# Gated recurrent block and expert-choice mixture of experts with final norm

A Trainium2 kernel in raw Bass, and a series of changes to it. Each change is traced through the code, then its result is given.

The kernel is one block of five engine programs that are ordered by explicit semaphores. A first phase computes the modulation, the gated recurrence and the branch projections. A router then sets the positions from which `choose` builds one selection matrix `S` per expert. In the expert loop of 8 passes, each with two experts of six feed-forward chunks, the tensor engine gathers tokens, multiplies by streamed weights, transposes the activations and accumulates the down product. The vector engine empties the PSUM banks, apart from the rows of banks 0 and 1 that the scalar engine reads, scales the down product into `o_pair`, copies the transposes of `G` into `GT`, and adds each `combine` from banks 6 and 7 to `x`. Several semaphores are raised before the loop by memsets, so that thresholds reaching back to earlier uses hold on the first pass.

## The inputs

The reference program's inputs, by name, type and shape:

~~~text
x_prompt: float32 [1, 128, 1024]
x_sample: float32 [1, 256, 1024]
state_rglru: float32 [1, 1, 2, 1024]
c: float32 [1, 1024]
c_ctx: float32 [1024]
w_ada: float32 [1, 1024, 6144]
b_ada: float32 [1, 6144]
norm1_g: float32 [1, 1024]
norm2_g: float32 [1, 1024]
w_in: float32 [1, 1024, 6144]
v_norm_g: float32 [1, 1024]
w_spatial: float32 [1, 8, 128, 128]
b_spatial: float32 [1, 8, 128]
conv_w: float32 [1, 4, 1024]
conv_b: float32 [1, 1024]
rg_w_a: float32 [1, 2, 8, 128, 128]
rg_b_a: float32 [1, 2, 1024]
rg_w_x: float32 [1, 2, 8, 128, 128]
rg_b_x: float32 [1, 2, 1024]
rg_lambda: float32 [1, 2, 1024]
w_br_a: float32 [1, 1024, 1024]
w_br_b: float32 [1, 1024, 1024]
w_out: float32 [1, 1024, 1024]
w_router: float32 [1, 1024, 16]
w_gate_e: float32 [1, 16, 1024, 2816]
w_up_e: float32 [1, 16, 1024, 2816]
w_down_e: float32 [1, 16, 2816, 1024]
final_norm_g: float32 [1024]
~~~

## The kernel

This version passes the check below. Parts that the changes do not touch are left out, as marked.

~~~python
from contextlib import ExitStack
import concourse.bass as bass
from concourse import mybir
D = 1024
P = 128
KT = D // P
TILES = 3
NCTX, NLAT = 128, 256
NTOK = NCTX + NLAT
GRID_W = 64
NE = 16
PAIRS = NE // 2
D_FF = 2816
UW = 512
FCH = [(f, min(UW, D_FF - f)) for f in range(0, D_FF, UW)]
NJ = len(FCH)
CAP_CTX, CAP_LAT = 2 * NCTX // NE, 2 * NLAT // NE
SL = 32
RG_C = 8.0
EPS = 1e-6
CONV_W = 4
SLOTS = 9
SLOT_F = KT * UW
# ... lines 24 to 30 left out
NCOLS = _at
ADA_FIRST = [2, 3, 0, 1]
ADA_LATER = [4, 5, 6, 7, 8, 9, 10, 11]
PHASE_UNITS = ([("ada", u) for u in ADA_FIRST] + [("in", 4), ("in", 5), ("rg", 0), ("in", 6), ("in", 7),
# ... lines 35 to 37 left out
NPH = len(PHASE_UNITS)
UNIT_AT = {u: n for n, u in enumerate(PHASE_UNITS)}
ADA_AT = {u: n for n, u in enumerate(ADA_FIRST + ADA_LATER)}
WIDE_BANKS = 5
WIDE, _EVAC = {}, []
def _groups(name, n, engines):
    WIDE[name] = len(_EVAC)
    _EVAC.extend(engines[i % len(engines)] for i in range(n))
# ... lines 46 to 59 left out
def emptied_by(engine, n):
    return sum(e == engine for e in _EVAC[:n])
PAIR_UNITS = []
# ... lines 63 to 68 left out
UPP = len(PAIR_UNITS)
assert UPP % SLOTS == 0
PAIR_AT = {u: n for n, u in enumerate(PAIR_UNITS)}
SLOT_ORDER = [0, 8, 5, 3, 4, 6, 7, 1, 2]
PH_LOADS = [sum(PH_SLOT0 + n % PH_SLOTS == s for n in range(NPH)) for s in range(SLOTS)]
def build(nc, x_prompt, x_sample, emb, cols, w_ada, b_ada, w_in, w_spatial_t, b_spatial, rg_w, w_br_a,
          w_br_b, w_out, w_router, w_gate, w_up, w_down, final_norm_g, y_prompt, y_sample, new_state):
    F32, I32 = mybir.dt.float32, mybir.dt.int32
    ALU, ACT, AX = mybir.AluOpType, mybir.ActivationFunctionType, mybir.AxisListType
    ctx = ExitStack()
    with ctx:
        def sb(name, shape, dt=F32):
            return ctx.enter_context(nc.sbuf_tensor(name, shape, dt))
        def sem(name):
            return ctx.enter_context(nc.semaphore(name))
# ... lines 84 to 87 left out
        col = sb("col", [P, NCOLS])
        ident = sb("ident", [P, P])
        c32 = sb("c32", [P, KT, 32])
        selb = sb("selb", [P, 2, P])
# ... lines 92 to 96 left out
        negsp = sb("negsp", [P, 2, KT])
        lam = sb("lam", [P, 4, 2 * KT])
        ss = sb("ss", [P, 4, 2 * TILES])
        rstd = sb("rstd", [P, 4, TILES])
        half = sb("half", [P, 1])
        tiny = sb("tiny", [P, 1])
        ns = sb("ns", [P, 2, KT])
        wr = sb("wr", [P, KT, NE])
        iota_i = sb("iota_i", [P, SL], I32)
        iota = sb("iota", [P, SL])
        posm = sb("posm", [P, TILES, NE + 1])
        aff = sb("aff", [P, TILES, NE])
        smax = sb("smax", [P, 3, TILES])
        def part(tensor, at, n):
            return tensor[:, at:at + n]
        def chan(at):
            return part(ring, at, KT * NTOK).rearrange("p (k t) -> p k t", k=KT)
# ... lines 114 to 130 left out
        def slot(s):
            return part(ring, s * SLOT_F, SLOT_F)
        def by_rows(s, width):
            return part(ring, s * SLOT_F, KT * width).rearrange("p (k n) -> p k n", k=KT)
        def by_ff(s, tiles):
            return part(ring, s * SLOT_F, tiles * D).rearrange("p (t n) -> p t n", t=tiles)
        HB = 2 * NTOK
        rbuf = [part(work, n * HB, HB).rearrange("p (d t) -> p d t", d=2) for n in range(2)]
        gibuf = [part(work, (2 + n) * HB, HB).rearrange("p (d t) -> p d t", d=2) for n in range(2)]
        qb, ab, om, hs = (part(work, (4 + n) * HB, HB).rearrange("p (d t) -> p d t", d=2) for n in range(4))
        junk_x = part(work, 4 * HB, D)
        tmpo = part(work, 4 * HB, 2 * UW).rearrange("p (b n) -> p b n", b=2)
# ... lines 143 to 152 left out
        xgT = [part(work, UW * (1 + n), UW).rearrange("p (k s) -> p k s", k=KT) for n in range(2)]
        sgact = [part(work, UW * (3 + n), UW) for n in range(2)]
        actT = [part(work, 2560 + 256 * n, 256).rearrange("p (f s) -> p f s", f=4) for n in range(2)]
        o_pair = part(work, 3072, D)
        GT = part(work, 4096, 2 * P).rearrange("p (b t) -> p b t", b=2)
        S = [part(work, 5120 + 96 * n, 96).rearrange("p (t s) -> p t s", t=TILES) for n in range(2)]
        G = part(work, 5312, 192).rearrange("p (b e s) -> p b e s", b=3, e=2)
        ns_t = work[0:2 * KT, 5504:5504 + P]
        bank = [ctx.enter_context(nc.psum_tensor(f"bank{n}", [P, 512], F32)) for n in range(8)]
# ... lines 162 to 178 left out
        aff_ready, aff_mm, pos_ready, pos_mm = (sem(n) for n in ("aff_ready", "aff_mm", "pos_ready", "pos_mm"))
        s_ready, gather_mm, xg_ready, xgt_mm, xgt_ready = (sem(n) for n in ("s_ready", "gather_mm", "xg_ready", "xgt_mm", "xgt_ready"))
        xgt_scaled = sem("xgt_scaled")
        gu_mm, silu_done, act_done, actt_mm, actt_ready = (sem(n) for n in ("gu_mm", "silu_done", "act_done", "actt_mm", "actt_ready"))
        down_mm, o_ready, g_ready, gt_mm, gt_ready = (sem(n) for n in ("down_mm", "o_ready", "g_ready", "gt_mm", "gt_ready"))
        comb_mm, comb_added, y_ready = sem("comb_mm"), sem("comb_added"), sem("y_ready")
        def vcol(name, *shape):
            at, n = COLS[name]
            v = col[:, at:at + n]
            if len(shape) == 2:
                v = v.rearrange("p (a b) -> p a b", a=shape[0])
            return v
        cw, cb = vcol("conv_w", CONV_W, KT), vcol("conv_b")
        st0 = vcol("state", 2, KT)
        def phase_slot(n):
            return PH_SLOT0 + n % PH_SLOTS
        def expert_loads(i, u):
            s = SLOT_ORDER[u % SLOTS]
            return s, 16 * (PH_LOADS[s] + u // SLOTS + 1) + i * (16 * (UPP // SLOTS))
        def phase_used(n):
            kind, u = PHASE_UNITS[n]
            if kind == "ada":
                return ada_mm, ADA_AT[u] + 1
            if kind == "rg":
                return wide_mm, WIDE[f"rg{KT - 1}"] + 4
            if kind == "in" and u in (6, 7):
                return wide_mm, WIDE[f"gr{4 * (u - 6) + 3}"] + 1
            name = {4: "xr", 5: "xr", 2: "v", 3: "v", 0: "u", 1: "u", 8: "glA", 9: "glA", 10: "glB", 11: "glB"}[u] \
                if kind == "in" else kind
            return wide_mm, WIDE[name] + (TILES if name in ("v", "out") else KT // 2) * (u % 2 + 1)
        def pair_used(i, u):
            p, kind, j = PAIR_UNITS[u]
            return (down_mm, i * (2 * NJ) + (NJ * p + j + 3)) if kind == "down" else (gu_mm, i * (2 * NJ) + (NJ * p + j + 1))
        def outs_before(q):
            return sum(2 if u // 2 == 2 else 1 for u in (ADA_FIRST + ADA_LATER)[:q])
        def comb_bank(c):
            return bank[6 + c % 2]
        SETS = ((0, 0, NCTX), (1, NCTX, NTOK))
        block = ctx.enter_context(nc.Block())
        @block.sync
        def _(sp):
            sources = {
                "ada": w_ada, "in": w_in, "br_a": w_br_a, "br_b": w_br_b, "out": w_out}
            for n, (kind, u) in enumerate(PHASE_UNITS):
                if n >= PH_SLOTS:
                    sp.wait_ge(*phase_used(n - PH_SLOTS))
# ... lines 225 to 230 left out
            def load(i, u, e):
                _, kind, j = PAIR_UNITS[u]
                f, w = FCH[j]
                s, _ = expert_loads(i, u)
                if kind == "down":
                    dst = by_ff(s, w // P)
                    src = w_down[bass.ds(e, 1), f:f + w, :].rearrange("e (t p) n -> p (e t) n", p=P)
                else:
                    dst = by_rows(s, w)
                    src = (w_gate if kind == "gate" else w_up)[bass.ds(e, 1), :, f:f + w]
                    src = src.rearrange("e (k p) n -> p (e k) n", p=P)
                sp.dma_start(dst, src).then_inc(slot_in[s], 16)
            def used(kind, u):
                return phase_used(UNIT_AT[kind, u])
# ... lines 245 to 258 left out
            def ahead(i, u):
                sp.wait_ge(*pair_used(i, u - SLOTS))
                nxt, v = divmod(u, UPP)
                load(i, v, i * 2 + (2 * nxt + PAIR_UNITS[v][0]))
            with sp.Fori(0, PAIRS - 1) as i:
                for u in range(SLOTS, UPP + SLOTS):
                    ahead(i, u)
            for u in range(SLOTS, UPP):
                ahead(PAIRS - 1, u)
            for t in range(TILES):
                sp.wait_ge(y_ready, t + 1)
# ... lines 270 to 273 left out
        def _(pool):
            count = [0]
            def link(ins):
                count[0] += 1
                ins.then_inc(link_p, 1)
                pool.wait_ge(link_p, count[0])
            link(pool.memset(c32[:, :, :], 0.0))
            pool.memset(half[:, :], -0.5)
            link(pool.memset(two_ones[:, :], 0.0))
            pool.memset(two_ones[:, 0:2], 1.0)
            pool.memset(posm[:, :, :], 0.0)
            pool.memset(selb[:, :, :], 0.0)
            link(pool.memset(ident[:, :], 0.0))
            for j in range(4):
                link(pool.affine_select(out=selb[:, :, :], in_=selb[:, :, :], compare_op=ALU.not_equal, fill=1.0,
                                        base=-32 * j, pattern=[[-1, 2], [0, P]], channel_multiplier=1))
            link(pool.affine_select(out=ident[:, :], in_=ident[:, :], compare_op=ALU.not_equal, fill=1.0,
                                    base=0, pattern=[[-1, P]], channel_multiplier=1))
            sg = selg[:, :].rearrange("p (h m s) -> p h m s", h=2, m=2)
            for m in range(2):
                sv = selb[:, 1 - m, 0:64].rearrange("p (h s) -> p h s", h=2)
                pool.tensor_copy(sg[:, :, m, :], sv)
            link(pool.iota(iota_i[:, :], pattern=[[1, SL]], base=1, channel_multiplier=0))
            pool.tensor_copy(iota[:, :], iota_i[:, :]).then_inc(consts, 1)
            def power(n):
                pool.wait_ge(ms_ready, n + 1)
                pool.tensor_tensor(rstd[:, n, :], ss[:, n, 0:TILES], half[:, 0:1].to_broadcast([P, TILES]),
                                   ALU.pow).then_inc(rstd_ready, 1)
            def gates_times_x(h):
                pool.wait_ge(emptied["a"], emptied_by("a", WIDE[f"rg{h}"] + 4))
                pool.wait_ge(conv_done, h + 1)
                g = gibuf[h % 2]
                pool.tensor_tensor(g, g, xc[:, h, :].unsqueeze(1).to_broadcast([P, 2, NTOK]),
                                   ALU.mult).then_inc(gx_done, 1)
            def states_times_gr(h):
                pool.wait_ge(scan_done, h + 1)
                pool.wait_ge(emptied["a"], emptied_by("a", WIDE[f"gr{h}"] + 1))
                link(pool.tensor_copy(ns[:, 0, h:h + 1], hs[:, 0, NCTX - 1:NCTX]))
                link(pool.tensor_copy(ns[:, 1, h:h + 1], hs[:, 1, 0:1]))
                link(pool.tensor_tensor(hs[:, 0, :], hs[:, 0, :], hs[:, 1, :], ALU.add))
                pool.tensor_tensor(grT[:, h, :], grT[:, h, :], hs[:, 0, :], ALU.mult).then_inc(yb_done, 1)
            power(0)
            for h in range(KT):
                gates_times_x(h)
                if h >= 1:
                    states_times_gr(h - 1)
            states_times_gr(KT - 1)
            for n in range(1, 4):
                power(n)
        @block.scalar
        def _(act):
            act.dma_start(col[:, :], cols).then_inc(col_in, 16)
            act.dma_start(x[:, 0, :], x_prompt).then_inc(x_in, 16)
            act.dma_start(x[:, 1:3, :], x_sample.rearrange("(t p) d -> p t d", p=P)).then_inc(x_in, 16)
            act.dma_start(embt, emb.rearrange("(t p) d -> p t d", p=P)).then_inc(emb_in, 16)
            act.dma_start(wr[:, :, :], w_router.rearrange("p (k e) -> p k e", k=KT)).then_inc(wr_in, 16)
            act.wait_ge(col_in, 16)
            act.wait_ge(link_p, 1)
            act.activation(c32[:, :, 0:2], vcol("c", KT, 2), ACT.Silu).then_inc(c32_ready, 1)
            act.wait_ge(lam_one, 1)
            act.activation(lam[:, 1, :], lam[:, 0, :], ACT.Exp, scale=-1.0).then_inc(lam_exp, 1)
            act.wait_ge(lam_one, 2)
            act.activation(lam[:, 3, :], lam[:, 2, :], ACT.Ln).then_inc(lam_ln, 1)
            def take(n, out, src, func, **kw):
                act.wait_ge(wide_mm, n + 1)
                return act.activation(out, src, func, **kw).then_inc(emptied["a"], 1)
            def modulated(name, out, mod):
                for k in range(1, KT, 2):
                    n = WIDE[name] + k
                    act.wait_ge(wide_mm, n + 1)
                    for m, a, b in SETS:
                        ins = act.activation(out[:, k, a:b], bank[n % WIDE_BANKS][:, a:b], ACT.Identity,
                                             scale=mod[:, 0, k, m:m + 1], bias=mod[:, 1, k, m:m + 1])
                    ins.then_inc(emptied["a"], 1)
# ... lines 348 to 355 left out
            def root(h):
                act.wait_ge(om_ready, h + 1)
                act.activation(om, om, ACT.Sqrt, bias=tiny[:, 0:1]).then_inc(sqrt_done, 1)
# ... lines 359 to 400 left out
            act.activation(exl, exl, ACT.Exp).then_inc(exp_ready, 1)
            with act.Fori(0, PAIRS) as i:
                for p in range(2):
                    for j, (_, w) in enumerate(FCH):
                        act.wait_ge(gu_mm, i * (2 * NJ) + (NJ * p + j + 1))
                        act.activation(sgact[j % 2][0:64, 0:w], bank[j % 2][0:64, 0:w],
                                       ACT.Silu).then_inc(silu_done, 1)
            act.wait_ge(gather_mm, NE + 1)
            act.dma_start(gfin, final_norm_g.to_broadcast([P, D])).then_inc(gf_in, 16)
        @block.vector
        def _(dve):
            count = [0]
            def link(ins):
                count[0] += 1
                ins.then_inc(link_v, 1)
                dve.wait_ge(link_v, count[0])
            dve.memset(tiny[:, :], 1e-30)
            dve.wait_ge(col_in, 16)
            L = vcol("rg_lambda")
            link(dve.tensor_scalar(lam[:, 1, :], L, -1.0, None, ALU.mult))
            dve.tensor_tensor(lam[:, 0, :], L, lam[:, 1, :], ALU.max).then_inc(lam_one, 1)
            dve.wait_ge(lam_exp, 1)
            dve.tensor_scalar(lam[:, 2, :], lam[:, 1, :], 1.0, None, ALU.add).then_inc(lam_one, 1)
            dve.wait_ge(lam_ln, 1)
            link(dve.tensor_scalar(lam[:, 2, :], lam[:, 2, :], -1.0, None, ALU.add))
            link(dve.tensor_scalar(lam[:, 0, :], lam[:, 2, :], 0.0, None, ALU.is_equal))
            dve.tensor_tensor(lam[:, 2, :], lam[:, 2, :], lam[:, 0, :], ALU.add)
            link(dve.tensor_tensor(lam[:, 3, :], lam[:, 3, :], lam[:, 0, :], ALU.add))
            link(dve.reciprocal(lam[:, 2, :], lam[:, 2, :]))
            link(dve.tensor_tensor(lam[:, 3, :], lam[:, 3, :], lam[:, 2, :], ALU.mult))
            link(dve.tensor_tensor(lam[:, 3, :], lam[:, 3, :], lam[:, 1, :], ALU.mult))
            link(dve.tensor_scalar(lam[:, 2, :], L, -1.0, 0.0, ALU.mult, ALU.max))
            link(dve.tensor_tensor(lam[:, 3, :], lam[:, 3, :], lam[:, 2, :], ALU.add))
            dve.tensor_scalar(negsp[:, :, :].rearrange("p d k -> p (d k)"), lam[:, 3, :], -RG_C / 2, None,
                              ALU.mult).then_inc(lam_ready, 1)
            dve.wait_ge(emb_in, 16)
            dve.wait_ge(x_in, 32)
            link(dve.tensor_tensor(x[:, 1:3, :], x[:, 1:3, :], embt, ALU.add))
            def mean_square(n, sums=1):
                if sums == 2:
                    link(dve.tensor_tensor(ss[:, n, 0:TILES], ss[:, n, 0:TILES], ss[:, n, TILES:2 * TILES], ALU.add))
                dve.tensor_scalar(ss[:, n, 0:TILES], ss[:, n, 0:TILES], 1.0 / D, EPS, ALU.mult,
                                  ALU.add).then_inc(ms_ready, 1)
                dve.wait_ge(rstd_ready, n + 1)
            def squares(n, t, src, junk):
                link(dve.tensor_tensor_reduce(out=junk, in0=src, in1=src, scale=1.0, scalar=0.0, op0=ALU.mult,
                                              op1=ALU.add, accum_out=ss[:, n, t:t + 1]))
            def normed(n, out, src, signal):
                for t in range(TILES):
                    dve.tensor_scalar(out[:, t, :], src[:, t, :], rstd[:, n, t:t + 1], None,
                                      ALU.mult).then_inc(signal, 1)
# ... lines 452 to 455 left out
            def ada(u):
# ... lines 457 to 472 left out
                ks = slice(4 * hf, 4 * hf + 4)
                got = bank[5][:, 0:8].rearrange("p (k m) -> p k m", m=2)
                bias = vcol("b_ada", 6, KT)[:, kind, ks].unsqueeze(2).to_broadcast([P, 4, 2])
                mod, gain = (mod1, vcol("norm1_g")) if kind < 2 else (mod2, vcol("norm2_g"))
                if kind in (0, 3):
                    dve.tensor_tensor(mod[:, 1, ks, :], got, bias, ALU.add).then_inc(mod_ready, 1)
                else:
                    link(dve.tensor_tensor(mod_raw[:, :, :], got, bias, ALU.add))
                    dve.scalar_tensor_tensor(out=mod[:, 0, ks, :], in0=mod_raw[:, :, :], scalar=1.0,
                                             in1=gain[:, ks].unsqueeze(2).to_broadcast([P, 4, 2]), op0=ALU.add,
                                             op1=ALU.mult).then_inc(mod_ready, 1)
            def modulated(name, out, mod):
                for k in range(0, KT, 2):
                    n = WIDE[name] + k
                    dve.wait_ge(wide_mm, n + 1)
                    for m, a, b in SETS:
                        ins = dve.tensor_scalar(out[:, k, a:b], bank[n % WIDE_BANKS][:, a:b],
                                                mod[:, 0, k, m:m + 1], mod[:, 1, k, m:m + 1], ALU.mult, ALU.add)
                    ins.then_inc(emptied["v"], 1)
# ... lines 492 to 509 left out
            def decay(h):
                t2 = rbuf[h % 2]
                dve.wait_ge(tanh_done, 2 * h + 2)
                link(dve.tensor_scalar(qb, t2, -1.0, 1.0, ALU.mult, ALU.add))
                link(dve.reciprocal(qb, qb))
                dve.tensor_scalar(ab, qb, 2.0, -1.0, ALU.mult, ALU.add)
                link(dve.scalar_tensor_tensor(out=om, in0=t2, scalar=-2.0, in1=qb, op0=ALU.mult, op1=ALU.mult))
                dve.scalar_tensor_tensor(out=om, in0=ab, scalar=1.0, in1=om, op0=ALU.add,
                                         op1=ALU.mult).then_inc(om_ready, 1)
            def scans(h):
                dve.wait_ge(sqrt_done, h + 1)
                dve.wait_ge(gx_done, h + 1)
                link(dve.tensor_tensor(om, om, gibuf[h % 2], ALU.mult))
                if h >= 1:
                    dve.wait_ge(yb_done, h)
                for m, a, b in SETS:
                    start = [0.0, 0.0] if m == 0 else [st0[:, d, h:h + 1] for d in range(2)]
                    dve.tensor_tensor_scan(hs[:, 0, a:b], ab[:, 0, a:b], om[:, 0, a:b], start[0], ALU.mult, ALU.add)
                    ins = dve.tensor_tensor_scan(hs[:, 1, a:b][:, ::-1], ab[:, 1, a:b][:, ::-1],
                                                 om[:, 1, a:b][:, ::-1], start[1], ALU.mult, ALU.add)
                ins.then_inc(scan_done, 1)
# ... lines 531 to 541 left out
            def three(ap):
                return ap.rearrange("p (t q) -> p t q", t=TILES)
# ... lines 544 to 591 left out
            lg = bank[6][:, 0:TILES * NE].rearrange("p (t e) -> p t e", t=TILES)
            link(dve.tensor_reduce(smax[:, 0, :], lg, AX.X, ALU.max))
            dve.tensor_tensor(exl, lg, smax[:, 0, :].unsqueeze(2).to_broadcast([P, TILES, NE]),
                              ALU.subtract).then_inc(sub_ready, 1)
            dve.wait_ge(exp_ready, 1)
            link(dve.tensor_reduce(smax[:, 1, :], exl, AX.X, ALU.add))
            link(dve.reciprocal(smax[:, 2, :], smax[:, 1, :]))
            dve.tensor_tensor(aff[:, :, :], exl, smax[:, 2, :].unsqueeze(2).to_broadcast([P, TILES, NE]),
                              ALU.mult).then_inc(aff_ready, 1)
            dve.memset(onesT, 1.0)
# ... lines 602 to 617 left out
            def choose(e, par):
                dve.tensor_tensor(S[par], iota[:, :].unsqueeze(1).to_broadcast([P, TILES, SL]),
                                  posm[:, :, bass.ds(e, 1)].to_broadcast([P, TILES, SL]),
                                  ALU.is_equal).then_inc(s_ready, 1)
            def gathered():
                dve.tensor_copy(xg, bank[6][:, :]).then_inc(xg_ready, 1)
            def modulate(par, n):
                for m, rows in ((1, slice(0, SL)), (0, slice(SL, 2 * SL))):
                    got = bank[7][:, :].rearrange("p (b h s) -> p h b s", b=4, h=2)[:, :, :, rows]
                    out = xgT[par].rearrange("p (h b) s -> p h b s", h=2)[:, :, :, rows]
                    for hf in range(2):
                        ks = slice(4 * hf, 4 * hf + 4)
                        last = dve.tensor_tensor(out[:, hf], got[:, hf],
                                                 mod2[:, 0, ks, m:m + 1].to_broadcast([P, 4, SL]), ALU.mult)
                last.then_inc(xgt_scaled, 1)
                dve.wait_ge(xgt_scaled, n)
                for m, rows in ((1, slice(0, SL)), (0, slice(SL, 2 * SL))):
                    last = dve.tensor_tensor(xgT[par][:, :, rows], xgT[par][:, :, rows],
                                             mod2[:, 1, :, m:m + 1].to_broadcast([P, KT, SL]), ALU.add)
                last.then_inc(xgt_ready, 1)
            def add_combined(c, n):
                t, hf = c // 2, c % 2
                dve.wait_ge(comb_mm, n + 1)
                hs_ = slice(hf * UW, (hf + 1) * UW)
                dve.tensor_tensor(x[:, t, hs_], x[:, t, hs_], comb_bank(c)[:, :], ALU.add).then_inc(comb_added, 1)
            def copy_act_t(n, j):
                dve.wait_ge(actt_mm, n + 3)
                dve.wait_ge(down_mm, n + 1)
                tiles = FCH[j][1] // P
                got = bank[2 + j % 2][:, 0:P * tiles].rearrange("p (f h s) -> p f h s", f=tiles, h=2)
                dve.tensor_copy(actT[j % 2][:, 0:tiles, :], got[:, :, 1, :]).then_inc(actt_ready, 1)
            choose(0, 0)
            dve.wait_ge(gather_mm, 1)
            gathered()
            dve.wait_ge(xgt_mm, 1)
            modulate(0, 1)
            dve.memset(o_pair, 0.0).then_inc(o_ready, 2)
            dve.memset(GT, 0.0).then_inc(gt_ready, 1)
            for n, (freed, uses) in enumerate(((act_done, 2), (actt_mm, 2), (actt_ready, 2), (down_mm, 2),
                                               (gt_mm, 1), (comb_added, 1))):
                dve.memset(lam[:, 0, n:n + 1], 0.0).then_inc(freed, uses)
            with dve.Fori(0, PAIRS) as i:
                for p in range(2):
                    e = i * 2 + p
                    for j, (_, w) in enumerate(FCH):
                        n = i * (2 * NJ) + (NJ * p + j)
                        if j >= 1:
                            copy_act_t(n - 1, j - 1)
                        dve.wait_ge(silu_done, n + 1)
                        dve.wait_ge(actt_mm, n + 1)
                        dve.tensor_tensor(sgact[j % 2][64:128, 0:w], sgact[j % 2][0:64, 0:w],
                                          bank[j % 2][64:128, 0:w], ALU.mult).then_inc(act_done, 1)
                        if j == 0:
                            dve.wait_ge(s_ready, e + 1)
                            dve.wait_ge(gt_mm, i + 1)
                            dve.tensor_tensor(G[:, 0:3:2, p, :], S[p][:, 1:3, :],
                                              aff[:, 1:3, bass.ds(e, 1)].to_broadcast([P, 2, SL]), ALU.mult)
                            dve.tensor_tensor(G[:, 1, p, :].unsqueeze(1), S[p][:, 0:1, :],
                                              aff[:, 0:1, bass.ds(e, 1)].to_broadcast([P, 1, SL]),
                                              ALU.mult).then_inc(g_ready, 1)
                            dve.wait_ge(gather_mm, e + 1)
                            choose(e + 1, 1 - p)
                        if j == 2:
                            dve.wait_ge(gather_mm, e + 2)
                            gathered()
                        if j == 3:
                            dve.wait_ge(xgt_mm, e + 2)
                            modulate(1 - p, e + 2)
                        if p == 0 and j >= 4:
                            for c in range(2 * (j - 4), 2 * (j - 4) + 2):
                                add_combined(c, i * 6 + c)
                        if p == 1 and j == 4:
                            dve.wait_ge(gt_mm, i + 2)
                            dve.tensor_copy(GT[:, 0, :], bank[6][:, 0:P])
                            dve.tensor_copy(GT[0:64, 1, :], bank[6][0:64, P:2 * P]).then_inc(gt_ready, 1)
                    if p == 0:
                        for c in (4, 5):
                            add_combined(c, i * 6 + c)
                    copy_act_t(i * (2 * NJ) + (NJ * p + NJ - 1), NJ - 1)
                    dve.wait_ge(down_mm, i * (2 * NJ) + (NJ * (p + 1) + 2))
                    for q, row in enumerate((32 * p, 64 + 32 * p, 32 * p, 64 + 32 * p)):
                        src, hf = slice(32 * q, 32 * q + 32), q // 2
                        last = dve.tensor_tensor(o_pair[row:row + 32, hf * UW:(hf + 1) * UW], bank[4 + p][src, :],
                                                 g2s[src, :], ALU.mult)
                    last.then_inc(o_ready, 1)
            for c in range(6):
                add_combined(c, PAIRS * 6 + c)
            dve.wait_ge(comb_added, (PAIRS + 1) * 6 + 1)
            dve.wait_ge(gf_in, 16)
            for t in range(TILES):
                squares(3, t, x[:, t, :], junk_f)
            mean_square(3)
            for t in range(TILES):
                dve.scalar_tensor_tensor(out=x[:, t, :], in0=x[:, t, :], scalar=rstd[:, 3, t:t + 1], in1=gfin,
                                         op0=ALU.mult, op1=ALU.mult).then_inc(y_ready, 1)
        @block.tensor
        def _(pe):
            def unit_in(kind, u):
                n = UNIT_AT[kind, u]
                s = phase_slot(n)
                pe.wait_ge(slot_in[s], 16 * (n // PH_SLOTS + 1))
                return s
            def wide(n):
                if n >= WIDE_BANKS:
                    e = _EVAC[n - WIDE_BANKS]
                    pe.wait_ge(emptied[e], emptied_by(e, n - WIDE_BANKS + 1))
                return bank[n % WIDE_BANKS]
            def all_emptied(n):
                for e in "va":
                    pe.wait_ge(emptied[e], emptied_by(e, n))
            def transposed(name):
                for k in range(KT):
                    to = wide(WIDE[name] + k)
                    for t in range(TILES):
                        ins = pe.transpose(to[:, t * P:(t + 1) * P], xh[:, t, k * P:(k + 1) * P], ident[:, :])
                    ins.then_inc(wide_mm, 1)
            def channel_major(kind, u, src, name):
                s = unit_in(kind, u)
                w = by_rows(s, UW)
                for b in range(4):
                    channel_block(w, b, src, WIDE[name] + 4 * (u % 2) + b)
            def channel_block(w, b, src, n):
                to = wide(n)
                for k in range(KT):
                    ins = pe.matmul(to[:, 0:NTOK], w[:, k, b * P:(b + 1) * P], src[:, k, :],
                                    start=(k == 0), stop=(k == KT - 1))
                ins.then_inc(wide_mm, 1)
            def token_major(kind, u, src, name):
                s = unit_in(kind, u)
                w = by_rows(s, UW)
                for t in range(TILES):
                    n = WIDE[name] + TILES * (u % 2) + t
                    to = wide(n)
                    for k in range(KT):
                        ins = pe.matmul(to[:, :], src[:, k, t * P:(t + 1) * P], w[:, k, :],
                                        start=(k == 0), stop=(k == KT - 1))
                    ins.then_inc(wide_mm, 1)
# ... lines 755 to 784 left out
            def ada(units):
                for a, b in zip(units, units[1:] + [None]):
                    if a == units[0]:
                        ada_rows(a)
                    if b is not None:
                        ada_rows(b)
                    ada_sums(a)
# ... lines 792 to 838 left out
            pe.wait_ge(mod_ready, outs_before(12))
            pe.transpose(bank[5][0:2 * KT, 0:P], ns[:, :, :].rearrange("p d k -> p (d k)"), ident[:, :])\
                .then_inc(ns_mm, 1)
            pe.wait_ge(xh_ready, 2 * TILES)
# ... lines 843 to 850 left out
            for t in range(TILES):
                ins = pe.transpose(bank[6][:, t * NE:(t + 1) * NE], lgT[:, t * P:(t + 1) * P], ident[0:NE, 0:NE])
            ins.then_inc(lg_tok, 1)
            pe.wait_ge(aff_ready, 1)
            for t in range(TILES):
                ins = pe.transpose(bank[7][0:NE, t * P:(t + 1) * P], aff[:, t, :], ident[:, :])
            ins.then_inc(aff_mm, 1)
            pe.wait_ge(pos_ready, 1)
            for t in range(TILES):
                ins = pe.transpose(bank[6][:, t * NE:(t + 1) * NE], posT[:, t * P:(t + 1) * P], ident[0:NE, 0:NE])
            ins.then_inc(pos_mm, 1)
            def gather(par):
                for t in (1, 0, 2):
                    for hf in range(2):
                        at = 64 * hf + (SL if t == 0 else 0)
                        ins = pe.matmul(bank[6][at:at + SL, :], S[par][:, t, :], xh[:, t, hf * UW:(hf + 1) * UW],
                                        start=(t != 2), stop=(t != 1))
                ins.then_inc(gather_mm, 1)
            def gathered_t():
                for b in range(4):
                    ins = pe.transpose(bank[7][:, b * P:(b + 1) * P], xg[:, b * P:(b + 1) * P], ident[:, :])
                ins.then_inc(xgt_mm, 1)
            def combine(c):
                t, hf = c // 2, c % 2
                rows = slice(64, 128) if t == 0 else slice(0, 64)
                pe.matmul(comb_bank(c)[:, :], GT[rows, 1 if t == 2 else 0, :], o_pair[rows, hf * UW:(hf + 1) * UW],
                          start=True, stop=True).then_inc(comb_mm, 1)
            def gate_up(i, p, j):
                n = i * (2 * NJ) + (NJ * p + j)
                w = FCH[j][1]
                slots = []
                for kind in ("gate", "up"):
                    s, loads = expert_loads(i, PAIR_AT[p, kind, j])
                    pe.wait_ge(slot_in[s], loads)
                    slots.append(by_rows(s, w))
                if j == 0:
                    pe.wait_ge(xgt_ready, i * 2 + (p + 1))
                pe.wait_ge(act_done, n + 1)
                for k in range(KT):
                    for q in range(2):
                        ins = pe.matmul(bank[j % 2][64 * q:64 * q + 64, 0:w], xgT[p][:, k, :], slots[q][:, k, :],
                                        start=(k == 0), stop=(k == KT - 1))
                ins.then_inc(gu_mm, 1)
            def act_t(i, p, j):
                n = i * (2 * NJ) + (NJ * p + j)
                pe.wait_ge(act_done, n + 3)
                pe.wait_ge(actt_ready, n + 1)
                for f in range(FCH[j][1] // P):
                    ins = pe.transpose(bank[2 + j % 2][:, f * P:(f + 1) * P],
                                       sgact[j % 2][:, f * P:(f + 1) * P], ident[:, :])
                ins.then_inc(actt_mm, 1)
            def down(i, p, j):
                n = i * (2 * NJ) + (NJ * p + j)
                s, loads = expert_loads(i, PAIR_AT[p, "down", j])
                tiles = FCH[j][1] // P
                w = by_ff(s, tiles)
                pe.wait_ge(slot_in[s], loads)
                pe.wait_ge(actt_ready, n + 3)
                if j == 0:
                    pe.wait_ge(o_ready, i * 2 + (p + 1))
                for f in range(tiles):
                    for q in range(2):
                        ins = pe.matmul(bank[4 + p][64 * q:64 * q + 64, :], actT[j % 2][:, f, :],
                                        w[:, f, q * UW:(q + 1) * UW], start=(j == 0 and f == 0),
                                        stop=(j == NJ - 1 and f == tiles - 1))
                ins.then_inc(down_mm, 1)
            pe.wait_ge(s_ready, 1)
            gather(0)
            pe.wait_ge(xg_ready, 1)
            gathered_t()
            with pe.Fori(0, PAIRS) as i:
                for p in range(2):
                    e = i * 2 + p
                    for j in range(NJ):
                        gate_up(i, p, j)
                        if j >= 1:
                            act_t(i, p, j - 1)
                        if j == 1:
                            pe.wait_ge(s_ready, e + 2)
                            pe.wait_ge(xg_ready, e + 1)
                            pe.wait_ge(comb_added, i * 6 + (6 * p + 1))
                            pe.wait_ge(gt_ready, i + 1)
                            gather(1 - p)
                        if j == 2:
                            pe.wait_ge(xg_ready, e + 2)
                            pe.wait_ge(xgt_ready, e + 1)
                            gathered_t()
                        if p == 0 and j >= 3:
                            for c in range(2 * (j - 3), 2 * (j - 3) + 2):
                                if c == 0:
                                    pe.wait_ge(gt_ready, i + 1)
                                    pe.wait_ge(o_ready, e + 2)
                                    pe.wait_ge(xgt_ready, e + 2)
                                if c >= 2:
                                    pe.wait_ge(comb_added, i * 6 + c)
                                combine(c)
                        if p == 1 and j == 3:
                            pe.wait_ge(g_ready, i * 2 + 2)
                            pe.transpose(bank[6][:, 0:P], G[:, 0:2, :, :].rearrange("p b e s -> p (b e s)"), ident[:, :])
                            pe.transpose(bank[6][0:64, P:2 * P], G[:, 2, :, :].rearrange("p e s -> p (e s)"),
                                         ident[:, :]).then_inc(gt_mm, 1)
                        if j >= 1:
                            down(i, p, j - 1)
                    act_t(i, p, NJ - 1)
                    down(i, p, NJ - 1)
            pe.wait_ge(gt_ready, PAIRS + 1)
            pe.wait_ge(o_ready, NE + 2)
            pe.wait_ge(xgt_ready, NE + 1)
            for c in range(6):
                if c >= 2:
                    pe.wait_ge(comb_added, PAIRS * 6 + c)
                combine(c)
def position_table():
    import numpy as np
    rr, cc = np.meshgrid(np.arange(NLAT // GRID_W, dtype=np.float32), np.arange(GRID_W, dtype=np.float32), indexing="ij")
    quarter = D // 4
    omega = (1.0 / (10000.0 ** (np.arange(quarter, dtype=np.float32) / np.float32(quarter)))).astype(np.float32)
    r, c = rr.reshape(-1)[:, None] * omega, cc.reshape(-1)[:, None] * omega
    return np.ascontiguousarray(np.concatenate([np.sin(r), np.cos(r), np.sin(c), np.cos(c)], axis=-1), np.float32)
def kernel(x_prompt, x_sample, state_rglru, c, c_ctx, w_ada, b_ada, norm1_g, norm2_g, w_in, v_norm_g,
           w_spatial, b_spatial, conv_w, conv_b, rg_w_a, rg_b_a, rg_w_x, rg_b_x, rg_lambda,
           w_br_a, w_br_b, w_out, w_router, w_gate_e, w_up_e, w_down_e, final_norm_g):
    import concourse.bacc as bacc
    import numpy as np
    from concourse.bass_utils import run_bass_kernel_spmd
    def columns(a):
        return np.asarray(a).reshape(-1, P).T
    conditions = np.stack([np.asarray(c_ctx).reshape(KT, P), np.asarray(c).reshape(KT, P)], axis=1)
    cols = np.concatenate([columns(conditions)] + [columns(a) for a in (
        norm1_g, norm2_g, b_ada, v_norm_g, conv_w, conv_b, rg_b_a, rg_b_x, rg_lambda, state_rglru)], axis=1)
    arrays = {
        "x_prompt": np.asarray(x_prompt)[0], "x_sample": np.asarray(x_sample)[0], "emb": position_table(),
        "cols": cols, "w_ada": np.asarray(w_ada)[0], "b_ada": np.asarray(b_ada), "w_in": np.asarray(w_in)[0],
        "w_spatial_t": np.asarray(w_spatial)[0].transpose(2, 0, 1).reshape(P, D),
# ... lines 985 to 991 left out
    arrays = {k: np.ascontiguousarray(v) for k, v in arrays.items()}
    outs = {"y_prompt": (NCTX, D), "y_sample": (NLAT, D), "new_state": (2 * KT, P)}
    nc = bacc.Bacc("TRN2", target_bir_lowering=False, num_devices=1)
    args = {k: nc.dram_tensor(f"in_{k}", v.shape, mybir.dt.from_np(v.dtype), kind="ExternalInput").ap()
            for k, v in arrays.items()}
    args |= {k: nc.dram_tensor(f"out_{k}", shape, mybir.dt.float32, kind="ExternalOutput").ap()
# ... lines 998 to 1003 left out
~~~

## The check

Each version is built for the chip and then run in the instruction-level simulator with its race detector on. The run must end, and the outputs must be finite and agree with the reference within bounds. A version can fail by a data race (a PSUM bank conflict among them), a semaphore race, a deadlock, NaN or inf, wrong values, a read of memory that it has not written, or a refusal by the build. The simulator fills memory that was never written with NaN and refuses most reads of bytes that still belong to an earlier tile.

## Change 1, to the kernel above

~~~diff
--- before.py
+++ after.py
@@ -942,7 +942,7 @@
                                     pe.wait_ge(o_ready, e + 2)
                                     pe.wait_ge(xgt_ready, e + 2)
                                 if c >= 2:
-                                    pe.wait_ge(comb_added, i * 6 + c)
+                                    pe.wait_ge(comb_added, i * 6 + (c - 1))
                                 combine(c)
                         if p == 1 and j == 3:
                             pe.wait_ge(g_ready, i * 2 + 2)
~~~

Inside the pair loop, the wait on `comb_added` that the tensor engine makes before `combine(c)` for `c >= 2` is lowered by one, to `i * 6 + (c - 1)`. Two things are to be checked: whether `add_combined(c - 2)` has finished reading `comb_bank(c)` before `combine(c)` writes it, and whether the seed of `comb_added` is counted correctly in the new threshold.

`comb_bank(c)` is `bank[6 + c % 2]`, so `combine(0)` and `combine(2)` both write bank 6. `add_combined(0, i * 6)` waits on `comb_mm`, reads bank 6 and raises `comb_added` once. `combine(0)` contracts over `slice(64, 128)` and `combine(2)` over `slice(0, 64)`, two row tiles of the array. The Trainium skill's page "PSUM — Partial Sum Buffer" leaves it to software to keep row tiles apart in one bank.

The seed puts 1 into `comb_added` and each pass adds 6, so pass i begins at `i * 6 + 1`. For `c == 2` the new threshold is the same `i * 6 + 1`; in pass 0 the seed alone meets it. In between, `gate_up` and `act_t` wait on `act_done` for the products of chunks 2 and 3, whose `gate_up` calls stand before `combine(0)`.

`combine(2)` therefore writes bank 6 with nothing ordering it after `combine(0)`. The read in `add_combined(0)` is unprotected too, but that read itself waits for `combine(0)`, so the two writes are met first.

Verdict: it fails with a data race.

Result: the version failed with a data race.

~~~text
PsumBankConflict: PSUM bank conflict (core 0): PE WRITE(bank6) and the earlier PE WRITE(bank6) both use PSUM bank 6, partitions 0-31, and nothing orders them: the earlier instruction is PE instruction #917 and engine PE is only synchronized with PE instructions through #916. PSUM collision: two Tensor Engine matmuls from different row tiles (stationary operands at SBUF partitions 64 and 0, tiling mode 64x128) write the same PSUM bank quadrant (partitions 0-127 and 0-127) without ordering. The PE array runs different row tiles of one tiling mode concurrently; on trn2 this is NRT error 1004 (PSUM_COLLISION) at 4 or more fp32 columns per matmul and silently wrong sums at 1-2 columns. Order the two with a semaphore wait, or put them on different banks. (neuron-cc's scheduler fences such pairs, in a pass concourse does not run; Tile serializes the accesses to each PSUM bank.)
[cut]
~~~

## Change 2, to the kernel above

~~~diff
--- before.py
+++ after.py
@@ -953,12 +953,12 @@
                             down(i, p, j - 1)
                     act_t(i, p, NJ - 1)
                     down(i, p, NJ - 1)
-            pe.wait_ge(gt_ready, PAIRS + 1)
+            pe.wait_ge(gt_ready, PAIRS)
             pe.wait_ge(o_ready, NE + 2)
             pe.wait_ge(xgt_ready, NE + 1)
             for c in range(6):
                 if c >= 2:
-                    pe.wait_ge(comb_added, PAIRS * 6 + c)
+                    pe.wait_ge(comb_added, PAIRS * 6 + (c - 1))
                 combine(c)
 def position_table():
     import numpy as np
~~~

After the pair loop, the tensor engine's wait on `gt_ready` drops to `PAIRS`, and its waits on `comb_added` in the last six combines each drop by one. Two things are to be checked: whether the last copies into `GT` are complete before `combine(0)` reads it, and whether `add_combined(c - 2)` has emptied `comb_bank(c)` before the closing `combine(c)` overwrites it.

`gt_ready` gets 1 from its seed and 1 per pass, 9 in all, so a wait for 8 does not cover the copies of pass 7. The next wait is `o_ready` at `NE + 2`, 18, which is 2 from the memset plus 16. The last of these comes from multiplies into `o_pair` rows 32, 96, 32 and 96, after the copies. Each output starts in another quadrant than the one before. By the Trainium skill's page "VectorE: DVE Perf Modes", such an instruction starts only when every earlier Vector instruction has finished. The copies into `GT` are complete.

`comb_added` leaves the loop at 1 + 48 = 49. For `c == 2` the wait asks for `PAIRS * 6 + 1`, also 49, so no closing add is awaited. `combine(0)` writes bank 6 from rows 64 to 127 and `combine(2)` writes it from rows 0 to 63, with only `combine(1)` into bank 7 between them.

Two row tiles write bank 6 unordered. `add_combined(0)` can lose its data as well, but it waits for `combine(0)`, so the writes are met first.

Verdict: it fails with a data race.

Result: the version failed with a data race.

~~~text
PsumBankConflict: PSUM bank conflict (core 0): PE WRITE(bank6) and the earlier PE WRITE(bank6) both use PSUM bank 6, partitions 0-31, and nothing orders them: the earlier instruction is PE instruction #3631 and engine PE is only synchronized with PE instructions through #3630. PSUM collision: two Tensor Engine matmuls from different row tiles (stationary operands at SBUF partitions 64 and 0, tiling mode 64x128) write the same PSUM bank quadrant (partitions 0-127 and 0-127) without ordering. The PE array runs different row tiles of one tiling mode concurrently; on trn2 this is NRT error 1004 (PSUM_COLLISION) at 4 or more fp32 columns per matmul and silently wrong sums at 1-2 columns. Order the two with a semaphore wait, or put them on different banks. (neuron-cc's scheduler fences such pairs, in a pass concourse does not run; Tile serializes the accesses to each PSUM bank.)
[cut]
~~~

## Change 3, to the kernel above

~~~diff
--- before.py
+++ after.py
@@ -652,10 +652,10 @@
             dve.wait_ge(xgt_mm, 1)
             modulate(0, 1)
             dve.memset(o_pair, 0.0).then_inc(o_ready, 2)
-            dve.memset(GT, 0.0).then_inc(gt_ready, 1)
-            for n, (freed, uses) in enumerate(((act_done, 2), (actt_mm, 2), (actt_ready, 2), (down_mm, 2),
-                                               (gt_mm, 1), (comb_added, 1))):
-                dve.memset(lam[:, 0, n:n + 1], 0.0).then_inc(freed, uses)
+            dve.memset(GT, 0.0).then_inc(act_done, 2)
+            dve.memset(smax[:, 0, :], 0.0).then_inc(actt_mm, 2)
+            dve.memset(smax[:, 1, :], 0.0).then_inc(actt_ready, 2)
+            dve.memset(smax[:, 2, :], 0.0).then_inc(down_mm, 2)
             with dve.Fori(0, PAIRS) as i:
                 for p in range(2):
                     e = i * 2 + p
@@ -669,7 +669,7 @@
                                           bank[j % 2][64:128, 0:w], ALU.mult).then_inc(act_done, 1)
                         if j == 0:
                             dve.wait_ge(s_ready, e + 1)
-                            dve.wait_ge(gt_mm, i + 1)
+                            dve.wait_ge(gt_mm, i)
                             dve.tensor_tensor(G[:, 0:3:2, p, :], S[p][:, 1:3, :],
                                               aff[:, 1:3, bass.ds(e, 1)].to_broadcast([P, 2, SL]), ALU.mult)
                             dve.tensor_tensor(G[:, 1, p, :].unsqueeze(1), S[p][:, 0:1, :],
@@ -687,7 +687,7 @@
                             for c in range(2 * (j - 4), 2 * (j - 4) + 2):
                                 add_combined(c, i * 6 + c)
                         if p == 1 and j == 4:
-                            dve.wait_ge(gt_mm, i + 2)
+                            dve.wait_ge(gt_mm, i + 1)
                             dve.tensor_copy(GT[:, 0, :], bank[6][:, 0:P])
                             dve.tensor_copy(GT[0:64, 1, :], bank[6][0:64, P:2 * P]).then_inc(gt_ready, 1)
                     if p == 0:
@@ -702,7 +702,7 @@
                     last.then_inc(o_ready, 1)
             for c in range(6):
                 add_combined(c, PAIRS * 6 + c)
-            dve.wait_ge(comb_added, (PAIRS + 1) * 6 + 1)
+            dve.wait_ge(comb_added, (PAIRS + 1) * 6)
             dve.wait_ge(gf_in, 16)
             for t in range(TILES):
                 squares(3, t, x[:, t, :], junk_f)
@@ -928,8 +928,8 @@
                         if j == 1:
                             pe.wait_ge(s_ready, e + 2)
                             pe.wait_ge(xg_ready, e + 1)
-                            pe.wait_ge(comb_added, i * 6 + (6 * p + 1))
-                            pe.wait_ge(gt_ready, i + 1)
+                            pe.wait_ge(comb_added, i * 6 + 6 * p)
+                            pe.wait_ge(gt_ready, i)
                             gather(1 - p)
                         if j == 2:
                             pe.wait_ge(xg_ready, e + 2)
@@ -938,11 +938,11 @@
                         if p == 0 and j >= 3:
                             for c in range(2 * (j - 3), 2 * (j - 3) + 2):
                                 if c == 0:
-                                    pe.wait_ge(gt_ready, i + 1)
+                                    pe.wait_ge(gt_ready, i)
                                     pe.wait_ge(o_ready, e + 2)
                                     pe.wait_ge(xgt_ready, e + 2)
                                 if c >= 2:
-                                    pe.wait_ge(comb_added, i * 6 + c)
+                                    pe.wait_ge(comb_added, i * 6 + (c - 1))
                                 combine(c)
                         if p == 1 and j == 3:
                             pe.wait_ge(g_ready, i * 2 + 2)
@@ -953,12 +953,12 @@
                             down(i, p, j - 1)
                     act_t(i, p, NJ - 1)
                     down(i, p, NJ - 1)
-            pe.wait_ge(gt_ready, PAIRS + 1)
+            pe.wait_ge(gt_ready, PAIRS)
             pe.wait_ge(o_ready, NE + 2)
             pe.wait_ge(xgt_ready, NE + 1)
             for c in range(6):
                 if c >= 2:
-                    pe.wait_ge(comb_added, PAIRS * 6 + c)
+                    pe.wait_ge(comb_added, PAIRS * 6 + (c - 1))
                 combine(c)
 def position_table():
     import numpy as np
~~~

The seeds of `gt_ready`, `gt_mm` and `comb_added` are removed and their waits lowered by one, while the memsets of `GT` and `smax` now seed the four remaining semaphores. Two things are to be checked: whether the `GT` memset is ordered before the first pass's `combine` reads `GT`, and whether every wait on the three unseeded semaphores still names the same event.

The memset of `GT` carries `.then_inc(act_done, 2)`. The tensor engine's `gate_up(0, 0, 0)` waits for `act_done` at `n + 1`, which is 1. The other increments come from the products in the loop, and the first of those needs `silu_done`, which follows this same `gate_up`. The wait passes only when the `GT` memset has completed, and `combine(0)` stands behind it, at `j == 3`. `o_pair` is covered by `o_ready` at 2, raised by its own memset.

The three unseeded semaphores each lose 1. `gt_mm` rises once per pass: `i` names the earlier passes' transposes of `G`, and `i + 1` at `j == 4` names this pass's. `gt_ready` at `i` names the earlier passes' copies into `GT`, and `PAIRS` names all eight.

`comb_added` rises by six per pass: `i * 6 + 6 * p` names whole groups of six. `i * 6 + (c - 1)` includes `add_combined(c - 2)`, the previous reader of `comb_bank(c)`. The closing 54 is 48 + 6. Each threshold fell by exactly its lost seed and names the same event.

Verdict: it passes the check.

Result: the version passed the check.

## Change 4, on top of change 3

~~~diff
--- before.py
+++ after.py
@@ -308,8 +308,8 @@
             def states_times_gr(h):
                 pool.wait_ge(scan_done, h + 1)
                 pool.wait_ge(emptied["a"], emptied_by("a", WIDE[f"gr{h}"] + 1))
-                link(pool.tensor_copy(ns[:, 0, h:h + 1], hs[:, 0, NCTX - 1:NCTX]))
-                link(pool.tensor_copy(ns[:, 1, h:h + 1], hs[:, 1, 0:1]))
+                pool.tensor_copy(ns[:, 0, h:h + 1], hs[:, 0, NCTX - 1:NCTX])
+                pool.tensor_copy(ns[:, 1, h:h + 1], hs[:, 1, 0:1])
                 link(pool.tensor_tensor(hs[:, 0, :], hs[:, 0, :], hs[:, 1, :], ALU.add))
                 pool.tensor_tensor(grT[:, h, :], grT[:, h, :], hs[:, 0, :], ALU.mult).then_inc(yb_done, 1)
             power(0)
@@ -675,7 +675,7 @@
                             dve.tensor_tensor(G[:, 1, p, :].unsqueeze(1), S[p][:, 0:1, :],
                                               aff[:, 0:1, bass.ds(e, 1)].to_broadcast([P, 1, SL]),
                                               ALU.mult).then_inc(g_ready, 1)
-                            dve.wait_ge(gather_mm, e + 1)
+                            dve.wait_ge(gather_mm, e)
                             choose(e + 1, 1 - p)
                         if j == 2:
                             dve.wait_ge(gather_mm, e + 2)
~~~

The two copies into `ns` in `states_times_gr` lose their `link` waits, and the wait before `choose(e + 1, 1 - p)` drops to `gather_mm` at `e`. Two things are to be checked: whether both copies read `hs` before the in-place add changes it, and whether the last gather to read `S[1 - p]` is complete before `choose` rewrites it.

The add in `states_times_gr` works in place and writes all 384 columns of `hs[:, 0, :]`. The first copy reads `hs[:, 0, NCTX - 1:NCTX]`, column 127 of that range; the second reads `hs[:, 1, 0:1]`, which the add only reads. `link` raises `link_p` on its instruction and waits behind it, so the add's own `link` comes too late for the copies, and the waits on `scan_done` and `emptied["a"]` stand in front of them. No wait lies between the read of column 127 and the write over it.

By the Trainium skill's "GPSIMD Engine Reference", each Q7 core serves its own 16 partitions and starts an instruction once its share of the one before is finished, so a chip would not be harmed. The check's rule is broken.

Expert x has gather number x + 1, and `choose(e + 1, 1 - p)` rewrites the matrix last gathered for expert e - 1, number e. `gather_mm` at `e` covers that. The missing order on `hs` remains, a data race in the Pool stream.

Verdict: it fails with a data race.

Result: the version failed with a data race.

~~~text
RaceCondition: Single-core race (core 0)
WRITE(work) without proper synchronization with prior op READ(work) which is Pool instruction #25, but this WRITE is only synchronized with Pool instructions through #23.
Prior Instruction I-445 :  PL TensorCopy wait:S[emptied_a]>=13 out=[dt.float32@ns_set:[[16, 128], [1, 1]]] in=[dt.float32@work_set+5503:[[6656, 128], [1, 1]]] 
Current Instruction I-447 :  PL TensorTensor out=[dt.float32@work_set+5376:[[6656, 128], [1, 384]]] in=[dt.float32@work_set+5376:[[6656, 128], [1, 384]], dt.float32@work_set+5760:[[6656, 128], [1, 384]]] op=AluOpType.add  update:S[link_p]++1
~~~

## Change 5, on top of change 3

~~~diff
--- before.py
+++ after.py
@@ -644,8 +644,8 @@
                 dve.wait_ge(actt_mm, n + 3)
                 dve.wait_ge(down_mm, n + 1)
                 tiles = FCH[j][1] // P
-                got = bank[2 + j % 2][:, 0:P * tiles].rearrange("p (f h s) -> p f h s", f=tiles, h=2)
-                dve.tensor_copy(actT[j % 2][:, 0:tiles, :], got[:, :, 1, :]).then_inc(actt_ready, 1)
+                dve.tensor_copy(actT[j % 2][:, 0:tiles, :].rearrange("p f s -> p (f s)"),
+                                bank[2 + j % 2][:, 0:64 * tiles]).then_inc(actt_ready, 1)
             choose(0, 0)
             dve.wait_ge(gather_mm, 1)
             gathered()
@@ -675,7 +675,7 @@
                             dve.tensor_tensor(G[:, 1, p, :].unsqueeze(1), S[p][:, 0:1, :],
                                               aff[:, 0:1, bass.ds(e, 1)].to_broadcast([P, 1, SL]),
                                               ALU.mult).then_inc(g_ready, 1)
-                            dve.wait_ge(gather_mm, e + 1)
+                            dve.wait_ge(gather_mm, e)
                             choose(e + 1, 1 - p)
                         if j == 2:
                             dve.wait_ge(gather_mm, e + 2)
@@ -896,8 +896,8 @@
                 pe.wait_ge(act_done, n + 3)
                 pe.wait_ge(actt_ready, n + 1)
                 for f in range(FCH[j][1] // P):
-                    ins = pe.transpose(bank[2 + j % 2][:, f * P:(f + 1) * P],
-                                       sgact[j % 2][:, f * P:(f + 1) * P], ident[:, :])
+                    ins = pe.transpose(bank[2 + j % 2][:, 64 * f:64 * f + 64],
+                                       sgact[j % 2][64:128, f * P:(f + 1) * P], ident[64:128, 64:128])
                 ins.then_inc(actt_mm, 1)
             def down(i, p, j):
                 n = i * (2 * NJ) + (NJ * p + j)
~~~

`act_t` now transposes only rows 64 to 127 of `sgact` into packed 64-column blocks that `copy_act_t` reads contiguously, and the `gather_mm` wait before `choose(e + 1, 1 - p)` drops to `e`. Two things are to be checked: whether the transposes' operands and output columns agree with the copy into `actT`, and whether the last gather from `S[1 - p]` has finished before `choose` overwrites it.

`ident[64:128, 64:128]` is a diagonal block of the identity, on the same partitions as `sgact[j % 2][64:128, f * P:(f + 1) * P]`. Each transpose fills 128 partitions by 64 columns, so column `64 * f + s` of the bank holds row 64 + s of block f. `actT` has blocks of 64, and flattened by `"p f s -> p (f s)"` its element `(f, s)` is position 64f + s, the same column. With 4 or 2 tiles, the copy reads 256 or 128 columns, all of them written. `actt_mm` at `n + 3`, with seed 2, awaits this transpose. `actt_ready` at `n + 1` awaits copy n - 2, the bank's previous reader. Operands and copy agree.

`gather(0)` before the loop is number 1 and each expert body adds one, so expert x has number x + 1. `choose(e + 1, 1 - p)` overwrites the matrix of expert e - 1, whose gather is number e, exactly the new threshold. The vector engine has by then passed `gather_mm` at e + 1 as well, at `j == 2` of the body before, or ahead of the loop for e = 0. `S[1 - p]` is free.

Verdict: it passes the check.

Result: the version passed the check.

## Change 6, to the kernel above

~~~diff
--- before.py
+++ after.py
@@ -669,7 +669,7 @@
                                           bank[j % 2][64:128, 0:w], ALU.mult).then_inc(act_done, 1)
                         if j == 0:
                             dve.wait_ge(s_ready, e + 1)
-                            dve.wait_ge(gt_mm, i + 1)
+                            dve.wait_ge(gt_mm, i)
                             dve.tensor_tensor(G[:, 0:3:2, p, :], S[p][:, 1:3, :],
                                               aff[:, 1:3, bass.ds(e, 1)].to_broadcast([P, 2, SL]), ALU.mult)
                             dve.tensor_tensor(G[:, 1, p, :].unsqueeze(1), S[p][:, 0:1, :],
~~~

The vector engine's wait on `gt_mm` before it writes `G` at `j == 0` is lowered from `i + 1` to `i`. Two things are to be checked: whether the previous pass's transposes of `G` are complete before `G` is rewritten, and whether the wait for `gt_mm` at `i + 2` before the `GT` copies precedes the next pass's write of `G` in the vector engine's order.

`G` is written by the vector engine at `j == 0` of each `p` and read by two tensor-engine transposes at `p == 1 and j == 3`. The second carries `.then_inc(gt_mm, 1)`, and matmuls complete in program order, so one increment covers both. With its seed of 1, `gt_mm` reaches i + 1 when the transposes of pass i - 1 are complete. The new threshold `i` alone would leave those transposes uncovered.

At `p == 1 and j == 4` of every pass the vector engine executes `dve.wait_ge(gt_mm, i + 2)`. In pass i - 1 that is a wait for i + 1, and the write of `G` in pass i comes later in the same stream. It cannot be reached before the previous transposes are complete. In pass 0 there are no earlier transposes to wait for.

Within a pass, the transposes wait for `g_ready` at `i * 2 + 2`, whose last increment sits on the write of `G` at `p == 1`. Both writes of a pass therefore precede its reads and follow those of the pass before.

Verdict: it passes the check.

Result: the version passed the check.

## Change 7, on top of change 5

~~~diff
--- before.py
+++ after.py
@@ -896,8 +896,8 @@
                 pe.wait_ge(act_done, n + 3)
                 pe.wait_ge(actt_ready, n + 1)
                 for f in range(FCH[j][1] // P):
-                    ins = pe.transpose(bank[2 + j % 2][:, 64 * f:64 * f + 64],
-                                       sgact[j % 2][64:128, f * P:(f + 1) * P], ident[64:128, 64:128])
+                    ins = pe.transpose(bank[2 + j % 2][:, f * P:(f + 1) * P],
+                                       sgact[j % 2][:, f * P:(f + 1) * P], ident[:, :])
                 ins.then_inc(actt_mm, 1)
             def down(i, p, j):
                 n = i * (2 * NJ) + (NJ * p + j)
~~~

`act_t` goes back to transposing all 128 rows of `sgact` into 128-column blocks of `bank[2 + j % 2]`, while `copy_act_t` is left as it was. Two things are to be checked: whether columns `0:64 * tiles` of that bank hold the transposed rows 64 to 127 for every `f`, and whether rows 0 to 63 of `sgact` stay unchanged while the transposes read them.

With all 128 rows as input, block f fills bank columns 128f to 128f + 127: first the transposed rows 0 to 63, then rows 64 to 127. Rows 0 to 63 of `sgact` hold the `ACT.Silu` output, and rows 64 to 127 hold its product with the up projection. `copy_act_t` takes `bank[2 + j % 2][:, 0:64 * tiles]` and puts column 64f + s into element `(f, s)` of `actT`. For four tiles, f = 0 receives silu of block 0, f = 1 the product of block 0, f = 2 silu of block 1, and f = 3 the product of block 1. No f holds its own product.

The next write to rows 0 to 63 of the same buffer is the silu of chunk n + 2, which waits for `gu_mm` at n + 3. That `gate_up` follows `act_t` of chunk n on the tensor engine, and matmuls complete in program order, so the rows stay unchanged during the read.

`down` then multiplies `w[:, f, ...]` by the wrong activations, and the error reaches `x` through `o_pair` and `combine`, so both token outputs are wrong.

Verdict: it gives wrong values.

Result: the version gave wrong values.

~~~text
output 0 (1, 128, 1024): relative error 1.027e+00 (under 2e-2 is asked for); farthest at (0, 29, 434): -19.521419525146484 for 16.526601791381836
output 1 (1, 256, 1024): relative error 7.355e-01 (under 2e-2 is asked for); farthest at (0, 71, 381): -15.98976993560791 for 10.734939575195312
output 2 (1, 1, 2, 1024): relative error 4.864e-05 (under 2e-2 is asked for); farthest at (0, 0, 1, 969): -5.639269828796387 for -5.637214183807373
~~~
